# Layer norm reciprocal standard deviation: GpSimd pow replaced by a ScalarE square root and a VectorE reciprocal, with the matching semaphores and constants

A Trainium2 kernel in raw Bass, reviewed for correctness before it was run.

## The reference

~~~python
import math
import jax, jax.numpy as jnp
from jax import lax
import numpy as np
D_MODEL = 1024
BATCH = 1
SEQ = 1024
DEPTH = 2
CHUNK = 64
N_META = 16
DA_HEADS = 4
DA_HEAD_DIM = 64
DA_QK_W = DA_HEADS * 2 * DA_HEAD_DIM
DA_V_W = DA_HEADS * 2 * DA_HEAD_DIM
SW_HEADS = 8
SW_KV_HEADS = 2
SW_GROUP = SW_HEADS // SW_KV_HEADS
SW_HEAD_DIM = 64
SW_Q_W = SW_HEADS * SW_HEAD_DIM
SW_KV_W = SW_KV_HEADS * SW_HEAD_DIM
WINDOW = 128
WIN_CHUNKS = WINDOW // CHUNK
N_BUCKETS = 32
MAX_DISTANCE = 128
N_BIAS_HEADS = DA_HEADS + SW_HEADS
D_FF = ((8 * D_MODEL // 3 + 255) // 256) * 256
OFF_AK = DA_QK_W
OFF_AV = 2 * DA_QK_W
OFF_BQ = OFF_AV + DA_V_W
OFF_BK = OFF_BQ + SW_Q_W
OFF_BV = OFF_BK + SW_KV_W
OFF_GA = OFF_BV + SW_KV_W
OFF_GB = OFF_GA + D_MODEL
D_IN = OFF_GB + D_MODEL
ALPHA = (2 * DEPTH) ** 0.25
BETA = (8 * DEPTH) ** -0.25
LN_EPS = 1e-5
RMS_EPS = 1e-5
Q_BLOCK = 128
NEG_INF = -1e30
kernel_name = 'hybrid_diffattn_swa_sinks_streaming_encoder'
def layer_norm(x, g, b):
    xf = x.astype(jnp.float32)
    mu = jnp.mean(xf, -1, keepdims=True)
    var = jnp.mean(jnp.square(xf - mu), -1, keepdims=True)
    return ((xf - mu) * lax.rsqrt(var + LN_EPS) * g + b).astype(x.dtype)
def rel_bucket(rel):
    half = N_BUCKETS // 2
    max_exact = half // 2
    base = jnp.where(rel > 0, half, 0)
    n = jnp.abs(rel)
    nf = jnp.maximum(n, 1).astype(jnp.float32)
    large = max_exact + (jnp.log(nf / max_exact) / math.log(MAX_DISTANCE / max_exact)
                         * (half - max_exact)).astype(jnp.int32)
    large = jnp.minimum(large, half - 1)
    return base + jnp.where(n < max_exact, n, large)
def diff_attention(aq, ak, av, pos, chunk, table, lam, lam_init, subln_g):
    B, L = aq.shape[0], aq.shape[1]
    q = aq.reshape(B, L, DA_HEADS, 2, DA_HEAD_DIM) * (DA_HEAD_DIM ** -0.5)
    k = ak.reshape(B, L, DA_HEADS, 2, DA_HEAD_DIM)
    v = av.reshape(B, L, DA_HEADS, 2 * DA_HEAD_DIM)
    def attend(args):
        qb, qpos, qchunk = args
        s = jnp.einsum('bqhmd,bkhmd->bhmqk', qb, k).astype(jnp.float32)
        bias = table[rel_bucket(pos[None, :] - qpos[:, None])]
        s = s + jnp.transpose(bias, (2, 0, 1)).astype(jnp.float32)[None, :, None]
        visible = chunk[None, :] <= qchunk[:, None]
        s = jnp.where(visible, s, NEG_INF)
        p = jax.nn.softmax(s, axis=-1)
        a = p[:, :, 0] - lam * p[:, :, 1]
        return jnp.einsum('bhqk,bkhe->bqhe', a.astype(v.dtype), v)
    o_meta = attend((q[:, :N_META], pos[:N_META], chunk[:N_META]))
    nb = (L - N_META) // Q_BLOCK
    qr = q[:, N_META:].reshape(B, nb, Q_BLOCK, DA_HEADS, 2, DA_HEAD_DIM).swapaxes(0, 1)
    pr = pos[N_META:].reshape(nb, Q_BLOCK)
    cr = chunk[N_META:].reshape(nb, Q_BLOCK)
    o_real = lax.map(attend, (qr, pr, cr))
    o_real = o_real.swapaxes(0, 1).reshape(B, L - N_META, DA_HEADS, 2 * DA_HEAD_DIM)
    o = jnp.concatenate([o_meta, o_real], axis=1)
    of = o.astype(jnp.float32)
    of = of * lax.rsqrt(jnp.mean(jnp.square(of), -1, keepdims=True) + RMS_EPS)
    o = (of * subln_g * (1.0 - lam_init)).astype(av.dtype)
    return o.reshape(B, L, DA_V_W)
def head_bias(table, qpos, kpos):
    b = table[rel_bucket(kpos[:, None, :] - qpos[:, :, None])]
    n, qn, kn = b.shape[0], b.shape[1], b.shape[2]
    return jnp.transpose(b, (0, 3, 1, 2)).reshape(n, SW_KV_HEADS, SW_GROUP, qn, kn).astype(jnp.float32)
def gqa_sink_attend(q, k, v, bias, valid, sink):
    s = jnp.einsum('bnqkgd,bnskd->bnkgqs', q, k).astype(jnp.float32) + bias[None]
    s = jnp.where(valid[None, :, None, None], s, NEG_INF)
    sk = sink.astype(jnp.float32)[None, None, :, :, None, None]
    m = jnp.maximum(jnp.max(s, -1, keepdims=True), sk)
    p = jnp.exp(s - m)
    p = p / (jnp.sum(p, -1, keepdims=True) + jnp.exp(sk - m))
    return jnp.einsum('bnkgqs,bnskd->bnqkgd', p.astype(v.dtype), v)
def window_keys(kc, km):
    nc = kc.shape[1]
    kpad = jnp.concatenate([jnp.zeros_like(kc[:, :WIN_CHUNKS - 1]), kc], axis=1)
    wins = jnp.concatenate([kpad[:, w:w + nc] for w in range(WIN_CHUNKS)], axis=2)
    meta = jnp.broadcast_to(km[:, None], (kc.shape[0], nc) + km.shape[1:])
    return jnp.concatenate([meta, wins], axis=2)
def swa_sinks(bq, bk, bv, pos, table, sinks):
    B, L = bq.shape[0], bq.shape[1]
    q = bq.reshape(B, L, SW_KV_HEADS, SW_GROUP, SW_HEAD_DIM) * (SW_HEAD_DIM ** -0.5)
    k = bk.reshape(B, L, SW_KV_HEADS, SW_HEAD_DIM)
    v = bv.reshape(B, L, SW_KV_HEADS, SW_HEAD_DIM)
    sink = sinks.reshape(SW_KV_HEADS, SW_GROUP)
    pm = pos[:N_META][None]
    o_m = gqa_sink_attend(q[:, None, :N_META], k[:, None, :N_META], v[:, None, :N_META],
                          head_bias(table, pm, pm), jnp.ones((1, 1, N_META), bool), sink)
    nc = (L - N_META) // CHUNK
    qc = q[:, N_META:].reshape(B, nc, CHUNK, SW_KV_HEADS, SW_GROUP, SW_HEAD_DIM)
    kc = k[:, N_META:].reshape(B, nc, CHUNK, SW_KV_HEADS, SW_HEAD_DIM)
    vc = v[:, N_META:].reshape(B, nc, CHUNK, SW_KV_HEADS, SW_HEAD_DIM)
    kw = window_keys(kc, k[:, :N_META])
    vw = window_keys(vc, v[:, :N_META])
    qpos = pos[N_META:].reshape(nc, CHUNK)
    win_chunk = jnp.arange(nc)[:, None] - (WIN_CHUNKS - 1) + jnp.arange(WIN_CHUNKS)[None, :]
    win_pos = N_META + (win_chunk[:, :, None] * CHUNK + jnp.arange(CHUNK)[None, None, :]).reshape(nc, WIN_CHUNKS * CHUNK)
    kpos = jnp.concatenate([jnp.broadcast_to(pos[:N_META][None], (nc, N_META)), win_pos], axis=1)
    valid = jnp.concatenate([jnp.ones((nc, N_META), bool), jnp.repeat(win_chunk >= 0, CHUNK, axis=1)], axis=1)
    o_r = gqa_sink_attend(qc, kw, vw, head_bias(table, qpos, kpos), valid[:, None, :], sink)
    return jnp.concatenate([o_m.reshape(B, N_META, SW_Q_W), o_r.reshape(B, L - N_META, SW_Q_W)], axis=1)
def hybrid_layer(x, pos, chunk, rel_bias, w_in, lq1, lk1, lq2, lk2, subln_g, sinks,
                 w_pa, w_pb, w_out, ln1_g, ln1_b, w_ffn_in, w_ffn_out, ln2_g, ln2_b, lam_init):
    h = jnp.einsum('bld,de->ble', x, w_in)
    aq, ak, av, bq, bk, bv, ga, gb = jnp.split(
        h, [OFF_AK, OFF_AV, OFF_BQ, OFF_BK, OFF_BV, OFF_GA, OFF_GB], axis=-1)
    lam = (jnp.exp(jnp.sum(lq1.astype(jnp.float32) * lk1.astype(jnp.float32)))
           - jnp.exp(jnp.sum(lq2.astype(jnp.float32) * lk2.astype(jnp.float32))) + lam_init)
    ya = jnp.einsum('ble,ed->bld', diff_attention(aq, ak, av, pos, chunk, rel_bias[:, :DA_HEADS],
                                                  lam, lam_init, subln_g), w_pa)
    yb = jnp.einsum('ble,ed->bld', swa_sinks(bq, bk, bv, pos, rel_bias[:, DA_HEADS:], sinks), w_pb)
    merged = jax.nn.sigmoid(ga) * ya + jax.nn.sigmoid(gb) * yb
    mix = jnp.einsum('bld,de->ble', merged, w_out)
    x = layer_norm(ALPHA * x + mix, ln1_g, ln1_b)
    gu = jnp.einsum('bld,df->blf', x, w_ffn_in)
    g, u = jnp.split(gu, [D_FF], axis=-1)
    f = jnp.einsum('blf,fd->bld', jax.nn.silu(g) * u, w_ffn_out)
    return layer_norm(ALPHA * x + f, ln2_g, ln2_b)
def setup_inputs(seed: int = 0) -> dict:
    key = jax.random.key(seed)
    ks = jax.random.split(key, 24)
    def nrm(k, shape, scale):
        return jax.random.normal(k, shape, jnp.float32) * scale
    return {
        'x': nrm(ks[0], (BATCH, SEQ, D_MODEL), 1.0),
        'meta_tokens': nrm(ks[1], (N_META, D_MODEL), 1.0),
        'ln_in_g': 1.0 + nrm(ks[2], (D_MODEL,), 0.05),
        'ln_in_b': nrm(ks[3], (D_MODEL,), 0.05),
        'rel_bias': nrm(ks[4], (N_BUCKETS, N_BIAS_HEADS), 0.5),
        'w_in': nrm(ks[5], (DEPTH, D_MODEL, D_IN), D_MODEL ** -0.5),
        'lambda_q1': nrm(ks[6], (DEPTH, DA_HEAD_DIM), 0.1),
        'lambda_k1': nrm(ks[7], (DEPTH, DA_HEAD_DIM), 0.1),
        'lambda_q2': nrm(ks[8], (DEPTH, DA_HEAD_DIM), 0.1),
        'lambda_k2': nrm(ks[9], (DEPTH, DA_HEAD_DIM), 0.1),
        'subln_g': 1.0 + nrm(ks[10], (DEPTH, 2 * DA_HEAD_DIM), 0.05),
        'sinks': nrm(ks[11], (DEPTH, SW_HEADS), 0.5),
        'w_proj_a': nrm(ks[12], (DEPTH, DA_V_W, D_MODEL), BETA * DA_V_W ** -0.5),
        'w_proj_b': nrm(ks[13], (DEPTH, SW_Q_W, D_MODEL), BETA * SW_Q_W ** -0.5),
        'w_out': nrm(ks[14], (DEPTH, D_MODEL, D_MODEL), BETA * D_MODEL ** -0.5),
        'ln1_g': 1.0 + nrm(ks[15], (DEPTH, D_MODEL), 0.05),
        'ln1_b': nrm(ks[16], (DEPTH, D_MODEL), 0.05),
        'w_ffn_in': nrm(ks[17], (DEPTH, D_MODEL, 2 * D_FF), D_MODEL ** -0.5),
        'w_ffn_out': nrm(ks[18], (DEPTH, D_FF, D_MODEL), BETA * D_FF ** -0.5),
        'ln2_g': 1.0 + nrm(ks[19], (DEPTH, D_MODEL), 0.05),
        'ln2_b': nrm(ks[20], (DEPTH, D_MODEL), 0.05),
    }
def reference(x, meta_tokens, ln_in_g, ln_in_b, rel_bias, w_in, lambda_q1, lambda_k1,
              lambda_q2, lambda_k2, subln_g, sinks, w_proj_a, w_proj_b, w_out, ln1_g, ln1_b,
              w_ffn_in, w_ffn_out, ln2_g, ln2_b):
    B = x.shape[0]
    meta = jnp.broadcast_to(meta_tokens[None].astype(x.dtype), (B, N_META, D_MODEL))
    h = layer_norm(jnp.concatenate([meta, x], axis=1), ln_in_g, ln_in_b)
    L = h.shape[1]
    pos = jnp.arange(L, dtype=jnp.int32)
    chunk = jnp.where(pos < N_META, 0, 1 + (pos - N_META) // CHUNK)
    for l in range(DEPTH):
        lam_init = 0.8 - 0.6 * math.exp(-0.3 * l)
        h = hybrid_layer(h, pos, chunk, rel_bias, w_in[l], lambda_q1[l], lambda_k1[l],
                         lambda_q2[l], lambda_k2[l], subln_g[l], sinks[l], w_proj_a[l],
                         w_proj_b[l], w_out[l], ln1_g[l], ln1_b[l], w_ffn_in[l], w_ffn_out[l],
                         ln2_g[l], ln2_b[l], lam_init)
    return h[:, N_META:]
_drawn_inputs = setup_inputs
def setup_inputs(seed=0):
    import zlib
    import numpy as np
    out = dict(_drawn_inputs(seed))
    spreads = {}
    factors = {'meta_tokens': 2.742,
     'lambda_q1': 64.0,
     'lambda_k1': 8.0,
     'lambda_q2': 8.0,
     'lambda_k2': 8.0,
     'subln_g': 8.0,
     'sinks': 35.375}
    for name, (base, spread) in spreads.items():
        noise = np.random.default_rng([zlib.crc32(name.encode()), seed]).standard_normal(out[name].shape)
        drawn = base * np.exp(spread * noise) if base else spread * noise
        out[name] = __import__('jax').numpy.asarray(drawn.astype(out[name].dtype))
    for name, factor in factors.items():
        out[name] = (out[name] * factor).astype(out[name].dtype)
    return out
~~~

## The kernel before

This version passed the check below.

Parts that the change does not touch are left out, as marked.

~~~python
import math
import numpy as np
import concourse.bass as bass
from concourse import mybir
F32 = mybir.dt.float32
F32R = mybir.dt.float32r
ALU = mybir.AluOpType
ACT = mybir.ActivationFunctionType
P = 128
DEPTH = 2
D = 1024
KT = D // P
META = 16
SEQ = 1024
TOK = META + SEQ
CHUNK = 64
DA_HEADS, SW_HEADS, SW_KV = 4, 8, 2
HD = 64
D_FF = 2816
FT = D_FF // P
FGROUPS = (8, 8, 6)
ALPHA = (2 * DEPTH) ** 0.25
LN_EPS = 1e-5
RMS_EPS = 1e-5
NEG = -1e30
N_BUCKETS, MAX_DISTANCE = 32, 128
N_BIAS = DA_HEADS + SW_HEADS
CH = [(0, 348), (348, 346), (694, 346)]
NCH = len(CH)
CW = 348
V_SLABS = 7
DA_SLABS = 8
SW_SLABS = 3
M_SLABS = 3 * KT
O_SLABS = KT
S_DA = V_SLABS
S_SW = S_DA + DA_SLABS
S_M = S_SW + SW_SLABS
S_O = S_M + M_SLABS
S_F = S_O + O_SLABS
SLABS = S_F + sum(2 * n + KT for n in FGROUPS)
TILES = 1 + SEQ // P
Q0 = [0] + [META + P * t for t in range(TILES - 1)]
NQ = [META] + [P] * (TILES - 1)
HEADS = DA_HEADS + SW_HEADS // SW_KV
BOFF = TOK - 1
BW = TOK + P
WOFF, WW = 2 * P + META, 3 * P + META
DCOL = TOK - P
SWD, SWF, SWD1, SWN, SWW = 64, 192, 208, 336, 352
SWP = 64
PC_LAM, PC_SUB, PC_SINK, PC_G1, PC_B1, PC_G2, PC_B2 = 0, 1, 2, 10, 18, 26, 34
NPAR = 42
# ... lines 54 to 85 left out
G_DA, G_M = 3 * S_DA, 3 * S_M
G_O = G_M + 12 * KT
G_F = G_O + 3 * O_SLABS
GR = Groups(3 * SLABS + 3 * KT, range(G_DA, G_M))
# ... lines 90 to 112 left out
TRB = [0]
# ... lines 114 to 149 left out
def ln_steps():
    return [(c if c < NCH else None, c - 1 if c else None) for c in range(NCH + 1)]
def bucket_onehot():
    half, exact = N_BUCKETS // 2, N_BUCKETS // 4
# ... lines 154 to 159 left out
def build(nc, xT, wst, par, lnin, lamv, table, onehot, eye, outT):
    def sem(name):
        return nc.alloc_semaphore(name)
# ... lines 163 to 190 left out
    T, _ = place("T", [P, 2, TOK])
    swb, _ = place("swb", [P, 2, 2, SWW])
    acc, _ = place("acc", [P, TOK])
    scr, _ = place("scr", [P, 6 * CW])
    scr_at = top[0] - 4 * 6 * CW
    pr2, o = place("pr2", [P, 2, TOK], at=scr_at)
    assert o <= top[0]
    pr = [pr01[:, 0], pr01[:, 1], pr2[:, :]]
    ident, _ = place("ident", [P, P])
    ones, _ = place("ones", [P, P])
    parb, _ = place("parb", [P, DEPTH, NPAR])
    cur, _ = place("cur", [P, NPAR])
    lng, _ = place("lng", [P, 2 * KT])
    stat, _ = place("stat", [P, 3, 16])
    lams, _ = place("lams", [P, DEPTH, 2])
    cst, _ = place("cst", [P, CW])
    assert top[0] <= 229344, top[0]
    SQ, VAR, RSTD, HALF = 0, 4 * CW, 5 * CW, 3 * CW
    scb = [nc.alloc_psum_tensor(f"scores{m}", [P, 2 * 512], F32) for m in range(2)]
    bank = [scb[b // 2][:, 512 * (b % 2):512 * (b % 2) + 512] for b in range(4)]
    bank += [nc.alloc_psum_tensor(f"bank{i}", [P, 512], F32)[:, :] for i in range(4, 8)]
    TB, OB = bank[6], bank[7]
    turning = [bank[6], bank[5]]
    brows = nc.dram_tensor("brows", [N_BIAS, BW], F32, kind="Internal").ap()
    drep = nc.dram_tensor("drep", [DA_HEADS, P, BW], F32, kind="Internal").ap()
    wrep = nc.dram_tensor("wrep", [SW_HEADS, P, WW], F32, kind="Internal").ap()
    raw_landed = [sem("raw_landed0"), sem("raw_landed1")]
    whi_ready, wlo_ready, group_ready = sem("whi_ready"), sem("wlo_ready"), sem("group_ready")
    bank_free = [sem(f"bank_free{i}") for i in range(6)]
    vtr_ready, vtr_used = sem("vtr_ready"), sem("vtr_used")
    bias_landed = [sem("bias_landed0"), sem("bias_landed1")]
    sbias_landed = [sem("sbias_landed0"), sem("sbias_landed1")]
    scores_ready, scores_used, part_max, nmx_ready = (
        sem("scores_ready"), sem("scores_used"), sem("part_max"), sem("nmx_ready"))
    exp_ready, sink_exp, den_ready, recip_ready, coef_ready, a_ready = (
        sem("exp_ready"), sem("sink_exp"), sem("den_ready"), sem("recip_ready"), sem("coef_ready"),
        sem("a_ready"))
    tr_ready, tr_evac, av_ready, sq_o, ms_ready, rms_ready, o_ready = (
        sem("tr_ready"), sem("tr_evac"), sem("av_ready"), sem("sq_o"), sem("ms_ready"), sem("rms_ready"),
        sem("o_ready"))
    at_clear, pad_ready, cur_ready = sem("at_clear"), sem("pad_ready"), sem("cur_ready")
    ghi_ready, g_ready, merged = sem("ghi_ready"), sem("g_ready"), sem("merged")
    hhi_ready, h_ready, y_ready = sem("hhi_ready"), sem("h_ready"), sem("y_ready")
    acc_done, mean_ready, xc_ready, sq_ready, sq_summed, var_ready, rstd_ready = (
        sem("acc_done"), sem("mean_ready"), sem("xc_ready"), sem("sq_ready"), sem("sq_summed"), sem("var_ready"),
        sem("rstd_ready"))
    xn_ready, xf_ready, xhi_ready, x_ready = sem("xn_ready"), sem("xf_ready"), sem("xhi_ready"), sem("x_ready")
    in_landed, par_landed, brow_landed, rep_landed, out_landed = (
        sem("in_landed"), sem("par_landed"), sem("brow_landed"), sem("rep_landed"), sem("out_landed"))
    cst_ready, lam_sum, lam_exp, lam_ready, brow_psum, brow_ready, mask_ready = (
        sem("cst_ready"), sem("lam_sum"), sem("lam_exp"), sem("lam_ready"), sem("brow_psum"), sem("brow_ready"),
        sem("mask_ready"))
    pe_waits, dve_waits, pool_waits = sem("pe_waits"), sem("dve_waits"), sem("pool_waits")
    BACC = 1 + NCH * KT
    MACC = 1 + NCH * (KT - 1)
    block = nc.Block()
    block.__enter__()
    @block.sync
    def _(sp):
        for dst, src in ((ident, eye), (parb, par), (lng, lnin), (tab, table), (oh, onehot)):
            sp.dma_start(dst[:], src).then_inc(par_landed, 16)
        sp.dma_start(lamb[:], lamv.partition_broadcast(P)).then_inc(par_landed, 16)
        for c0, cw in CH:
            sp.dma_start(y[:, :, c0:c0 + cw], xT[:, :, c0:c0 + cw]).then_inc(in_landed, 16)
        sp.dma_start(wraw[:, 0], wst[0]).then_inc(raw_landed[0], 16)
# ... lines 256 to 275 left out
    def _(pe):
        X, G = (xhi, xlo), (ghi, glo)
        for primed in (group_ready, scores_ready, tr_ready):
            pe.sem_inc(primed, 1)
        def group(src, k0, nk, slot, c, g, tiles=None):
            _, b, uses = g
            c0, cw = CH[c]
            pe.wait_ge(bank_free[b], past(uses))
            hi, lo = src
            for k in range(k0, k0 + nk):
# ... lines 286 to 288 left out
                for n, (w, x) in enumerate(((whi, hi), (whi, lo), (wlo, hi))):
                    mm = pe.matmul(bank[b][:, 0:cw], w[:, slot, k], x[:, k, c0:c0 + cw],
                                   start=(k == k0 and n == 0), stop=(k == k0 + nk - 1 and n == 2))
            mm.then_inc(group_ready, 1)
        def layer_norm(n):
            def mean(c):
                c0, cw = CH[c]
                pe.wait_ge(acc_done, at_least(n * BACC + (MACC + c + 1)))
                if c:
                    pe.wait_ge(xc_ready, at_least(n * 24 + 8 * c))
                pe.matmul(OB[:, 0:cw], ones[:, :], acc[:, c0:c0 + cw], start=True, stop=True) \
                    .then_inc(mean_ready, 1)
            mean(0)
            for c, (_, cw) in enumerate(CH):
                for k in range(KT):
                    e = 8 * c + k
                    if k == KT - 1 and c + 1 < NCH:
                        mean(c + 1)
                    pe.wait_ge(sq_ready, at_least(n * 24 + (e + 1)))
                    if k == 0 and c:
                        pe.wait_ge(var_ready, at_least(n * 3 + c))
                    pe.matmul(TB[:, 0:cw], ones[:, :], scr[:, SQ + (e % 4) * CW:SQ + (e % 4) * CW + cw],
                              start=(k == 0), stop=(k == KT - 1)).then_inc(sq_summed, 1)
        def scores(L, hh, i, reg):
            q0, nq, qp = Q0[i], NQ[i], hh % 2
            t = tile(L, hh, i, reg)
            kp = qp if is_da(hh) else 0
            for m in range(2):
                rows = slice(HD * m, HD * m + HD)
                q = Q[rows, qp, q0:q0 + nq]
                if t.c or m:
                    pe.wait_ge(scores_used, past(t * 2 + (m - 1)))
                    if i == 0:
# ... lines 322 to 350 left out
        def transposes(L, st, n, reg):
# ... lines 352 to 355 left out
            else:
                pe.wait_ge(exp_ready, at_least(t * 2 + 2))
            if not is_da(hh) and i >= 2:
                pe.wait_ge(pad_ready, at_least(Lin(1, [(L, 1)])))
            for b0 in range(0, len(bl), 4):
# ... lines 361 to 405 left out
                        if c == 0:
                            pe.wait_ge(wlo_ready, at_least(slabn(L, s, 4, reg) + 1))
                        group(X, 0, KT, s % 2, c, fill_group(L, hh, so, c, reg))
                if n >= 1:
                    out_transpose(L, st, n - 1, reg)
                if 0 <= n < len(st):
                    values(L, st, n, reg)
        pe.wait_ge(par_landed, 96)
        for j, (c0, cw) in enumerate(((0, 512), (512, 512), (1024, BW - 1024))):
            mm = pe.matmul(bank[j][0:N_BIAS, 0:cw], tab[:, :], oh[:, c0:c0 + cw], start=True, stop=True)
        mm.then_inc(brow_psum, 1)
        pe.wait_ge(brow_ready, 1)
        pe.wait_ge(cst_ready, 2)
        layer_norm(Lin(0))
        with pe.Fori(0, DEPTH) as L:
            for s in range(V_SLABS):
                pe.wait_ge(wlo_ready, at_least(slabn(L, s) + 1))
                for c in range(NCH):
                    group(X, 0, KT, s % 2, c, GR.at(L, 3 * s + c), Lin(0, [(L, 48)]) if s == 0 else None)
                if 1 <= s <= 5:
                    v = s - 1
                    for c in range(NCH):
                        _, b, uses = GR.at(L, 3 * v + c)
                        pe.wait_ge(bank_free[b], past(uses + 1))
                    for b in range(3):
# ... lines 431 to 447 left out
            with pe.Fori(0, KT // 2) as m:
                for r in range(2):
                    for gate in range(2):
                        s = S_M + 3 * r + gate
                        pe.wait_ge(wlo_ready, at_least(slabn(L, s, 6, m) + 1))
                        for c in range(NCH):
                            group(X, 0, KT, s % 2, c, GR.at(L, G_M + 12 * r + 3 * gate + c, 24, m))
                    s = S_M + 3 * r + 2
                    pe.wait_ge(wlo_ready, at_least(slabn(L, s, 6, m) + 1))
                    for c in range(NCH):
                        if r == 0:
                            pe.wait_ge(g_ready, at_least(Lin(8 * c + 8, [(L, 48)])))
                        for ab in range(2):
                            group(G, 4 * ab, 4, s % 2, c, GR.at(L, G_M + 12 * r + 6 + 2 * c + ab, 24, m))
            with pe.Fori(0, O_SLABS // 2) as m:
                for r in range(2):
                    pe.wait_ge(wlo_ready, at_least(slabn(L, S_O + r, 2, m) + 1))
                    for c in range(NCH):
                        if r == 0:
                            pe.wait_ge(g_ready, at_least(Lin(24 + 8 * c + 8, [(L, 48)])))
# ... lines 468 to 470 left out
            for n in FGROUPS:
                with pe.Fori(0, n) as t:
                    for r in range(2):
                        pe.wait_ge(wlo_ready, at_least(slabn(L, s + r, 2, t) + 1))
                        for c in range(NCH):
                            group(X, 0, KT, (s + r) % 2, c, GR.at(L, g + 3 * r + c, 6, t),
                                  Lin(24, [(L, 48)]) if hs == 0 and r == 0 else None)
                s, g, hs = s + 2 * n, g + 6 * n, hs + n
                pe.wait_ge(h_ready, past(Lin(3 * hs, [(L, 3 * FT)])))
                pe.sem_inc(pe_waits, 1)
                with pe.Fori(0, KT // 2) as m:
                    for r in range(2):
                        pe.wait_ge(wlo_ready, at_least(slabn(L, s + r, 2, m) + 1))
                        for c in range(NCH):
                            group(G, 0, n, (s + r) % 2, c, GR.at(L, g + 3 * r + c, 6, m))
                s, g = s + KT, g + 3 * KT
            layer_norm(Lin(2, [(L, 2)]))
    @block.scalar
    def _(act):
# ... lines 490 to 496 left out
        def evac(g, dst, c, func=ACT.Copy, scale=1.0):
            count, b, _ = g
            act.wait_ge(group_ready, past(count + 1))
            act.activation(dst, bank[b][:, 0:CH[c][1]], func, scale=scale).then_inc(bank_free[b], 1)
        def layer_norm(n, gb, k0):
            for c, d in ln_steps():
                if c is not None:
                    c0, cw = CH[c]
                    for k in range(KT):
                        e = 8 * c + k
                        act.wait_ge(xc_ready, at_least(n * 24 + (e + 1)))
                        if e >= 4:
                            act.wait_ge(sq_summed, at_least(n * 24 + (e - 3)))
                        act.activation(scr[:, SQ + (e % 4) * CW:SQ + (e % 4) * CW + cw], y[:, k, c0:c0 + cw],
                                       ACT.Square).then_inc(sq_ready, 1)
                if d is not None:
                    c0, cw = CH[d]
                    for k in range(KT):
                        act.wait_ge(xf_ready, at_least(n * 24 + (8 * d + k + 1)))
                        act.activation(xhi[:, k, c0:c0 + cw], y[:, k, c0:c0 + cw], ACT.Copy).then_inc(xhi_ready, 1)
        def load_bias(buf, h):
            for p0, c0, c1 in ((0, 0, TOK - CHUNK), (CHUNK, TOK - CHUNK, TOK)):
                src = bass.AP(tensor=drep.tensor, offset=h * (P * BW) + (p0 * (BW - 1) + BOFF - DCOL + c0),
                              ap=[[BW - 1, P - p0], [1, c1 - c0]])
                act.dma_start(T[p0:P, buf, c0:c1], src).then_inc(bias_landed[buf], 16)
        def load_window_bias(j):
            for p0, p1, c0, w, d0 in ((0, CHUNK, 0, CHUNK, -CHUNK),
                                      (0, P, SWD, CHUNK, 0), (CHUNK, P, SWD + CHUNK, CHUNK, CHUNK),
# ... lines 525 to 530 left out
        def exps(L, hh, i, reg):
# ... lines 532 to 534 left out
            for m in range(2):
                nmx = stat[0:nq, par, 2 + m:3 + m]
                act.activation(pr[par][0:nq, m, c0:c1], pr[par][0:nq, m, c0:c1], ACT.Exp, bias=nmx,
                               accum_out=stat[0:nq, par, 4 + m:5 + m]).then_inc(exp_ready, 1)
            if not is_da(hh):
                act.activation(stat[0:nq, par, 6:8], stat[0:nq, par, 6:8], ACT.Exp).then_inc(sink_exp, 1)
        def attention(L, hhs, reg):
            st = steps(hhs)
            for n in range(-2, len(st) + 1):
                if n + 2 < len(st) and st[n + 2][1] == 0:
                    hh = st[n + 2][0]
                    act.wait_ge(scores_used, past(tile(L, hh, 0, reg) * 2))
                    if is_da(hh):
                        load_bias((hh + 1) % 2, reg * 2 + 1 if hh == 0 else reg * (-2) + 2)
                    elif hh < HEADS - 1:
                        load_window_bias(hh + 1 - DA_HEADS)
                if n >= 1 and is_da(st[n - 1][0]):
                    hh, i = st[n - 1]
                    par, nq = ppar(hh, i), NQ[i]
# ... lines 554 to 583 left out
                if 0 <= n < len(st):
                    hh, i = st[n]
                    for so, c in fill(hh, i):
                        s, nxt = fill_slab(hh) + so, hh + 1
                        g = fill_group(L, hh, so, c, reg)
                        c0, cw = CH[c]
                        if c == 0:
                            next_hi(L, s, g, 4, reg)
                            act.wait_ge(scores_ready, past(tile(L, hh, 0, reg) * 2))
                        evac(g, (Q, K)[so][:, nxt % 2, c0:c0 + cw], c, scale=(0.125, 1.0)[so])
        for primed in (*bank_free, tr_evac):
            act.sem_inc(primed, 1)
        act.wait_ge(lam_sum, 2 * DEPTH)
        act.activation(lams[:, :, :], lams[:, :, :], ACT.Exp).then_inc(lam_exp, 1)
        split_hi(Lin(0), 0, 16)
        act.wait_ge(mask_ready, 2)
        act.wait_ge(rep_landed, 16 * N_BIAS)
        load_bias(0, 0)
        act.wait_ge(cst_ready, 2)
        act.wait_ge(par_landed, 96)
        layer_norm(Lin(0), lng, 0)
        with act.Fori(0, DEPTH) as L:
            act.wait_ge(scores_used, past(Lin(0, [(L, 2 * HEADS * TILES)])))
            load_window_bias(0)
            for s in range(V_SLABS):
                next_hi(L, s, GR.at(L, 3 * s))
                for c in range(NCH):
                    c0, cw = CH[c]
                    g = GR.at(L, 3 * s + c)
                    if s < 5:
                        if c == 0 and s:
                            act.wait_ge(vtr_ready, at_least(Lin(3 * s, [(L, 15)])))
                        evac(g, pr[0][:, 0, c0:c0 + cw], c)
# ... lines 617 to 622 left out
            with act.Fori(0, KT // 2) as m:
                for r in range(2):
                    for gate in range(2):
                        s, g = S_M + 3 * r + gate, G_M + 12 * r + 3 * gate
                        next_hi(L, s, GR.at(L, g, 24, m), 6, m)
                        act.wait_ge(merged, past(Lin(3 * r, [(L, 24), (m, 6)])))
                        for c, (c0, cw) in enumerate(CH):
                            evac(GR.at(L, g + c, 24, m), scr[:, HALF * gate + c0:HALF * gate + c0 + cw], c, ACT.Sigmoid)
                    next_hi(L, S_M + 3 * r + 2, GR.at(L, G_M + 12 * r + 6, 24, m), 6, m)
            with act.Fori(0, O_SLABS // 2) as m:
# ... lines 633 to 636 left out
            for n in FGROUPS:
                with act.Fori(0, n) as t:
                    next_hi(L, s, GR.at(L, g, 6, t), 2, t)
                    act.wait_ge(hhi_ready, past(Lin(3 * hs, [(L, 3 * FT), (t, 3)])))
                    for c, (c0, cw) in enumerate(CH):
                        evac(GR.at(L, g + c, 6, t), scr[:, c0:c0 + cw], c, ACT.Silu)
                    next_hi(L, s + 1, GR.at(L, g + 3, 6, t), 2, t)
                s, g, hs = s + 2 * n, g + 6 * n, hs + n
# ... lines 645 to 649 left out
    @block.vector
    def _(dve):
        def layer_norm(n, gb, k0):
            for c, d in ln_steps():
                if c is not None:
                    c0, cw = CH[c]
                    dve.wait_ge(mean_ready, at_least(n * 3 + (c + 1)))
                    for k in range(KT):
                        dve.tensor_tensor(y[:, k, c0:c0 + cw], y[:, k, c0:c0 + cw], OB[:, 0:cw], ALU.subtract) \
                            .then_inc(xc_ready, 1)
                if d is not None:
                    c0, cw = CH[d]
                    dve.wait_ge(sq_summed, at_least(n * 24 + 8 * (d + 1)))
                    dve.tensor_scalar(scr[:, VAR:VAR + cw], TB[:, 0:cw], LN_EPS, None, ALU.add).then_inc(var_ready, 1)
                    rstd = scr[:, RSTD:RSTD + cw]
                    dve.wait_ge(rstd_ready, at_least(n * 3 + (d + 1)))
                    dve.wait_ge(sq_ready, at_least(n * 24 + (8 * d + 8)))
                    for k in range(KT):
                        dve.scalar_tensor_tensor(out=y[:, k, c0:c0 + cw], in0=y[:, k, c0:c0 + cw],
                                                 scalar=gb[:, k0 + k:k0 + k + 1], in1=rstd, op0=ALU.mult,
                                                 op1=ALU.mult).then_inc(xn_ready, 1)
                    for k in range(KT):
                        dve.wait_ge(xn_ready, at_least(n * 24 + (8 * d + k + 1)))
                        dve.tensor_scalar(y[:, k, c0:c0 + cw], y[:, k, c0:c0 + cw],
                                          gb[:, k0 + KT + k:k0 + KT + k + 1], None, ALU.add).then_inc(xf_ready, 1)
        def output(L, st, n, reg):
            hh, i = st[n]
            t, par, nq = tile(L, hh, i, reg), ppar(hh, i), NQ[i]
# ... lines 678 to 689 left out
        def combine(L, hh, i, reg):
# ... lines 691 to 695 left out
            if not is_da(hh):
                s = sw_tile(L, hh, i)
                dve.wait_ge(sink_exp, at_least(s + 1))
                dve.tensor_tensor(st(4, 6), st(4, 6), st(6, 8), ALU.add).then_inc(den_ready, 1)
                dve.wait_ge(den_ready, at_least(s + 1))
            dve.reciprocal(st(8, 10), st(4, 6)).then_inc(recip_ready, 1)
            dve.wait_ge(recip_ready, at_least(t + 1))
            if is_da(hh):
# ... lines 704 to 707 left out
                dve.scalar_tensor_tensor(out=p[0], in0=p[1], scalar=st(9, 10), in1=p[0], op0=ALU.mult,
                                         op1=ALU.add).then_inc(a_ready, 1)
        def score_tile(L, st, n, reg):
            hh, i = st[n]
            t, par, nq, q0 = tile(L, hh, i, reg), ppar(hh, i), NQ[i], Q0[i]
            dve.wait_ge(tr_ready, past(p_transposed(L, st, n - 3, reg) + batches(*st[n - 3]) if n >= 3
                                       else transposed(L, *st[0], reg)))
            if i == 0 and is_da(hh):
                dve.wait_ge(bias_landed[hh], at_least(Lin(32, [(L, 64), (reg, 32)])))
            elif i == 0:
                dve.wait_ge(sbias_landed[hh % 2], at_least(Lin(112 * ((hh - DA_HEADS) // 2 + 1), [(L, 224)])))
            for m in range(2):
                dve.wait_ge(scores_ready, past(t * 2 + (m + 1)))
                dve.sem_inc(dve_waits, 1)
                if is_da(hh):
                    w, b0 = q0 + nq, DCOL - q0
                    bias = lambda a, b: T[0:nq, hh % 2, b0 + a:b0 + b]
                    first = min(w, 1024)
                    last = w <= 1024
                    mx = stat[0:nq, par, m:m + 1]
                    ins = dve.tensor_tensor_reduce(pr[par][0:nq, m, 0:first], scb[m][0:nq, 0:first], bias(0, first),
                                                   1.0, -3.0e38, ALU.add, ALU.max,
                                                   mx if last else stat[0:nq, par, 14 + m:15 + m])
                    if not last:
# ... lines 732 to 737 left out
                        ins = dve.tensor_tensor_reduce(pr[par][0:nq, m, first:w],
                                                       bank[4][0:nq, META * m:META * m + w - first],
                                                       bias(first, w), 1.0, stat[0:nq, par, 14 + m:15 + m],
                                                       ALU.add, ALU.max, mx)
                else:
                    sink = PC_SINK + hh - DA_HEADS + 4 * m
                    c0, c1 = p_cols(hh, i)
                    b0 = SWD1 if i == 1 else c0 - SWP
                    ins = dve.tensor_tensor_reduce(pr[par][0:nq, m, c0:c1], scb[m][0:nq, c0 - SWP:c1 - SWP],
                                                   swb[0:nq, hh % 2, m, b0:b0 + c1 - c0], 1.0,
                                                   cur[0:nq, sink:sink + 1], ALU.add, ALU.max,
                                                   stat[0:nq, par, m:m + 1])
                ins.then_inc(scores_used, 1)
# ... lines 751 to 755 left out
        def attention(L, hhs, reg):
            st = steps(hhs)
            for n in range(-2, len(st) + 1):
                if 0 <= n + 1 < len(st) and is_da(st[n + 1][0]):
                    combine(L, *st[n + 1], reg)
                if n >= 1:
                    output(L, st, n - 1, reg)
                if 0 <= n < len(st) and not is_da(st[n][0]):
                    combine(L, *st[n], reg)
                if n + 2 < len(st):
                    score_tile(L, st, n + 2, reg)
        for primed in (hhi_ready, scores_used, o_ready, vtr_used):
            dve.sem_inc(primed, 1)
        dve.memset(ones[:, :], 1.0 / D).then_inc(cst_ready, 1)
        dve.memset(cst[:, :], -0.5).then_inc(cst_ready, 1)
        dve.wait_ge(par_landed, 96)
        for l in range(DEPTH):
            for a in range(2):
                dve.tensor_tensor_reduce(lamj[:, :], lamb[:, l, 2 * a, :], lamb[:, l, 2 * a + 1, :], 1.0, 0.0,
                                         ALU.mult, ALU.add, lams[:, l, a:a + 1]).then_inc(lam_sum, 1)
                dve.wait_ge(lam_sum, 2 * l + a + 1)
        dve.wait_ge(lam_exp, 1)
        for l in range(DEPTH):
            lam_init = 0.8 - 0.6 * math.exp(-0.3 * l)
            dve.tensor_tensor(parb[:, l, PC_LAM:PC_LAM + 1], lams[:, l, 1:2], lams[:, l, 0:1], ALU.subtract) \
                .then_inc(lam_ready, 1)
            dve.wait_ge(lam_ready, 3 * l + 1)
            dve.tensor_scalar(parb[:, l, PC_LAM:PC_LAM + 1], parb[:, l, PC_LAM:PC_LAM + 1], -lam_init, None,
                              ALU.add).then_inc(lam_ready, 1)
            dve.tensor_scalar(parb[:, l, PC_SUB:PC_SUB + 1], parb[:, l, PC_SUB:PC_SUB + 1], 1.0 - lam_init, None,
                              ALU.mult).then_inc(lam_ready, 1)
# ... lines 787 to 791 left out
        with dve.Fori(0, DEPTH) as L:
# ... lines 793 to 808 left out
            dve.wait_ge(tr_evac, past(transposed(L, HEADS, 0)))
            for c, (c0, cw) in enumerate(CH):
                for k in range(KT):
                    dve.tensor_copy(ghi[:, k, c0:c0 + cw], y[:, k, c0:c0 + cw]).then_inc(ghi_ready, 1)
# ... lines 813 to 816 left out
            with dve.Fori(0, KT // 2) as m:
                for r in range(2):
                    for c, (c0, cw) in enumerate(CH):
                        for ab in range(2):
                            _, gb, gu = GR.at(L, G_M + 12 * r + 3 * ab + c, 24, m)
                            dve.wait_ge(bank_free[gb], past(gu + 1))
                            count, b, _ = GR.at(L, G_M + 12 * r + 6 + 2 * c + ab, 24, m)
                            dve.wait_ge(group_ready, past(count + 1))
                            gate = scr[:, HALF * ab + c0:HALF * ab + c0 + cw]
                            dve.tensor_tensor(gate, gate, bank[b][:, 0:cw], ALU.mult).then_inc(bank_free[b], 1)
            dve.wait_ge(group_ready, past(GR.at(L, G_O)[0]))
# ... lines 828 to 833 left out
            with dve.Fori(0, O_SLABS // 2) as m:
                for r in range(2):
                    for c, (c0, cw) in enumerate(CH):
# ... lines 837 to 840 left out
                        dve.scalar_tensor_tensor(out=yk, in0=hk.bitcast(F32), scalar=ALPHA, in1=bank[b][:, 0:cw],
                                                 op0=ALU.mult, op1=ALU.add).then_inc(bank_free[b], 1)
                        dve.wait_ge(bank_free[b], past(uses + 1))
                        dve.scalar_tensor_tensor(out=yk, in0=lk.bitcast(F32), scalar=ALPHA, in1=yk, op0=ALU.mult,
                                                 op1=ALU.add).then_inc(y_ready, 1)
            layer_norm(Lin(1, [(L, 2)]), cur, PC_G1)
            s, g, hs = S_F, G_F, 0
            for n in FGROUPS:
                with dve.Fori(0, n) as t:
                    dve.wait_ge(h_ready, past(Lin(3 * hs, [(L, 3 * FT), (t, 3)])))
                    for c, (c0, cw) in enumerate(CH):
                        _, gb, gu = GR.at(L, g + c, 6, t)
                        dve.wait_ge(bank_free[gb], past(gu + 1))
                        count, b, uses = GR.at(L, g + 3 + c, 6, t)
                        hf = scr[:, HALF + c0:HALF + c0 + cw]
                        dve.wait_ge(group_ready, past(count + 1))
                        dve.tensor_tensor(hf, scr[:, c0:c0 + cw], bank[b][:, 0:cw], ALU.mult).then_inc(bank_free[b], 1)
                        dve.wait_ge(bank_free[b], past(uses + 1))
                        dve.tensor_copy(ghi[:, bass.ds(t, 1), c0:c0 + cw].rearrange("p a q -> p (a q)"), hf) \
                            .then_inc(hhi_ready, 1)
                s, g, hs = s + 2 * n, g + 6 * n, hs + n
                with dve.Fori(0, KT // 2) as m:
                    for r in range(2):
                        for c, (c0, cw) in enumerate(CH):
                            count, b, _ = GR.at(L, g + 3 * r + c, 6, m)
                            yk = y[:, bass.ds(m * 2 + r, 1), c0:c0 + cw].rearrange("p a q -> p (a q)")
                            dve.wait_ge(group_ready, past(count + 1))
                            dve.scalar_tensor_tensor(out=yk, in0=yk, scalar=ALPHA if hs == n else 1.0,
                                                     in1=bank[b][:, 0:cw], op0=ALU.mult,
                                                     op1=ALU.add).then_inc(bank_free[b], 1)
                s, g = s + KT, g + 3 * KT
            layer_norm(Lin(2, [(L, 2)]), cur, PC_G2)
    @block.gpsimd
    def _(pool):
# ... lines 875 to 879 left out
            split_lo(slabn(L, s + 1, per, reg), (s + 1) % 2)
        def clear_acc(n):
            if n.t:
                pool.wait_ge(mean_ready, at_least(n * 3))
                pool.sem_inc(pool_waits, 1)
            pool.memset(acc[:, :], 0.0).then_inc(acc_done, 1)
        def add_y(n, src, e, c, per=0, reg=None):
            c0, cw = CH[c]
            prev = n * BACC + (1 + e)
            pool.wait_ge(acc_done, at_least(Lin(prev.c, prev.t + tuple(term(reg, per)))))
            pool.tensor_tensor(acc[:, c0:c0 + cw], acc[:, c0:c0 + cw], src, ALU.add).then_inc(acc_done, 1)
        def layer_norm(n):
            def rstd(d):
                cw = CH[d][1]
                pool.wait_ge(var_ready, at_least(n * 3 + (d + 1)))
                pool.tensor_tensor(scr[:, RSTD:RSTD + cw], scr[:, VAR:VAR + cw], cst[:, 0:cw], ALU.pow) \
                    .then_inc(rstd_ready, 1)
            rstd(0)
            for d, (c0, cw) in enumerate(CH):
                for k in range(KT):
                    pool.wait_ge(xhi_ready, at_least(n * 24 + (8 * d + k + 1)))
                    pool.tensor_tensor(xlo[:, k, c0:c0 + cw], y[:, k, c0:c0 + cw],
                                       xhi[:, k, c0:c0 + cw].bitcast(F32), ALU.subtract).then_inc(x_ready, 1)
                    if k == 3 and d + 1 < NCH:
                        rstd(d + 1)
        def attention(L, hhs, reg):
            st = steps(hhs)
            for n in range(-2, len(st) + 1):
                if n >= 1 and is_da(st[n - 1][0]):
                    hh, i = st[n - 1]
                    par, nq, d = ppar(hh, i), NQ[i], da_tile(L, hh, i, reg)
                    pool.wait_ge(sq_o, at_least(d + 1))
                    pool.sem_inc(pool_waits, 1)
                    pool.tensor_scalar(stat[0:nq, par, 11:12], stat[0:nq, par, 10:11], 1.0 / P, RMS_EPS, ALU.mult,
                                       ALU.add).then_inc(ms_ready, 1)
                    pool.wait_ge(ms_ready, at_least(d + 1))
                    pool.tensor_tensor(stat[0:nq, par, 12:13], stat[0:nq, par, 11:12], cst[0:nq, 0:1], ALU.pow) \
                        .then_inc(rms_ready, 1)
                if 0 <= n < len(st):
                    hh, i = st[n]
                    for so, c in fill(hh, i):
                        if c == 0:
                            next_lo(L, fill_slab(hh) + so, 4, reg)
        for primed in (merged, h_ready):
            pool.sem_inc(primed, 1)
        pool.memset(T[:, :, TOK - CHUNK:TOK], NEG).then_inc(mask_ready, 1)
        pool.memset(swb[:, :, :, :], NEG).then_inc(mask_ready, 1)
        pool.wait_ge(cst_ready, 2)
        clear_acc(Lin(0))
        split_lo(Lin(0), 0)
        for k in range(KT):
            for c, (c0, cw) in enumerate(CH):
                if k == 0:
                    pool.wait_ge(in_landed, 16 * NCH)
                add_y(Lin(0), y[:, k, c0:c0 + cw], 3 * k + c, c)
        layer_norm(Lin(0))
        pool.wait_ge(lam_ready, 3 * DEPTH)
        with pool.Fori(0, DEPTH) as L:
            pool.tensor_copy(cur[:, :], parb[:, bass.ds(L, 1), :].rearrange("p a n -> p (a n)")).then_inc(cur_ready, 1)
            for s in range(V_SLABS):
# ... lines 940 to 950 left out
            with pool.Fori(0, KT // 2) as m:
                for r in range(2):
                    for j in range(3):
                        next_lo(L, S_M + 3 * r + j, 6, m)
                    for c, (c0, cw) in enumerate(CH):
                        for ab in range(2):
                            _, b, uses = GR.at(L, G_M + 12 * r + 6 + 2 * c + ab, 24, m)
                            pool.wait_ge(bank_free[b], past(uses + 1))
                        yk = y[:, bass.ds(m * 2 + r, 1), c0:c0 + cw].rearrange("p a q -> p (a q)")
                        pool.tensor_tensor(yk, scr[:, c0:c0 + cw], scr[:, HALF + c0:HALF + c0 + cw],
                                           ALU.add).then_inc(merged, 1)
            for c, (c0, cw) in enumerate(CH):
                for k in range(KT):
                    pool.wait_ge(ghi_ready, at_least(Lin(24 + 8 * c + k + 1, [(L, 48)])))
# ... lines 965 to 967 left out
            with pool.Fori(0, O_SLABS // 2) as m:
                for r in range(2):
                    next_lo(L, S_O + r, 2, m)
                    for c, (c0, cw) in enumerate(CH):
                        pool.wait_ge(y_ready, at_least(Lin(3 * r + c + 1, [(L, 24), (m, 6)])))
                        yk = y[:, bass.ds(m * 2 + r, 1), c0:c0 + cw].rearrange("p a q -> p (a q)")
# ... lines 974 to 977 left out
            for n in FGROUPS:
                with pool.Fori(0, n) as t:
                    next_lo(L, s, 2, t)
                    next_lo(L, s + 1, 2, t)
                    for c, (c0, cw) in enumerate(CH):
                        pool.wait_ge(hhi_ready, past(Lin(3 * hs + c + 1, [(L, 3 * FT), (t, 3)])))
                        gh, gl = (z[:, bass.ds(t, 1), c0:c0 + cw].rearrange("p a q -> p (a q)") for z in (ghi, glo))
# ... lines 985 to 1032 left out
def kernel(x, meta_tokens, ln_in_g, ln_in_b, rel_bias, w_in, lambda_q1, lambda_k1, lambda_q2, lambda_k2,
# ... lines 1034 to 1056 left out
    aps = {k: nc.dram_tensor(k, v.shape, mybir.dt.from_np(v.dtype), kind="ExternalInput").ap()
           for k, v in arrays.items()}
    outT = nc.dram_tensor("outT", (P, KT, SEQ), F32, kind="ExternalOutput").ap()
# ... lines 1060 to 1064 left out
~~~

## The change

The layer norm used to add epsilon on VectorE and raise the variance to the power -0.5 on GpSimd, one pass over each token chunk. The change has ScalarE read the summed squares straight from PSUM and take `ACT.Sqrt` with epsilon as its bias. VectorE then takes the reciprocal into the same `RSTD` columns. This removes the GpSimd hop from the norm's critical path and lets the constant tile shrink from `CW` columns to two.

~~~diff
--- before.py
+++ after.py
@@ -202,11 +202,11 @@
     cur, _ = place("cur", [P, NPAR])
     lng, _ = place("lng", [P, 2 * KT])
     stat, _ = place("stat", [P, 3, 16])
     lams, _ = place("lams", [P, DEPTH, 2])
-    cst, _ = place("cst", [P, CW])
+    cst, _ = place("cst", [P, 2])
     assert top[0] <= 229344, top[0]
-    SQ, VAR, RSTD, HALF = 0, 4 * CW, 5 * CW, 3 * CW
+    SQ, STD, RSTD, HALF = 0, 4 * CW, 5 * CW, 3 * CW
     scb = [nc.alloc_psum_tensor(f"scores{m}", [P, 2 * 512], F32) for m in range(2)]
     bank = [scb[b // 2][:, 512 * (b % 2):512 * (b % 2) + 512] for b in range(4)]
     bank += [nc.alloc_psum_tensor(f"bank{i}", [P, 512], F32)[:, :] for i in range(4, 8)]
     TB, OB = bank[6], bank[7]
@@ -230,10 +230,10 @@
         sem("o_ready"))
     at_clear, pad_ready, cur_ready = sem("at_clear"), sem("pad_ready"), sem("cur_ready")
     ghi_ready, g_ready, merged = sem("ghi_ready"), sem("g_ready"), sem("merged")
     hhi_ready, h_ready, y_ready = sem("hhi_ready"), sem("h_ready"), sem("y_ready")
-    acc_done, mean_ready, xc_ready, sq_ready, sq_summed, var_ready, rstd_ready = (
-        sem("acc_done"), sem("mean_ready"), sem("xc_ready"), sem("sq_ready"), sem("sq_summed"), sem("var_ready"),
+    acc_done, mean_ready, xc_ready, sq_ready, sq_summed, std_ready, rstd_ready = (
+        sem("acc_done"), sem("mean_ready"), sem("xc_ready"), sem("sq_ready"), sem("sq_summed"), sem("std_ready"),
         sem("rstd_ready"))
     xn_ready, xf_ready, xhi_ready, x_ready = sem("xn_ready"), sem("xf_ready"), sem("xhi_ready"), sem("x_ready")
     in_landed, par_landed, brow_landed, rep_landed, out_landed = (
         sem("in_landed"), sem("par_landed"), sem("brow_landed"), sem("rep_landed"), sem("out_landed"))
@@ -305,9 +305,9 @@
                     if k == KT - 1 and c + 1 < NCH:
                         mean(c + 1)
                     pe.wait_ge(sq_ready, at_least(n * 24 + (e + 1)))
                     if k == 0 and c:
-                        pe.wait_ge(var_ready, at_least(n * 3 + c))
+                        pe.wait_ge(std_ready, at_least(n * 3 + c))
                     pe.matmul(TB[:, 0:cw], ones[:, :], scr[:, SQ + (e % 4) * CW:SQ + (e % 4) * CW + cw],
                               start=(k == 0), stop=(k == KT - 1)).then_inc(sq_summed, 1)
         def scores(L, hh, i, reg):
             q0, nq, qp = Q0[i], NQ[i], hh % 2
@@ -414,9 +414,9 @@
         for j, (c0, cw) in enumerate(((0, 512), (512, 512), (1024, BW - 1024))):
             mm = pe.matmul(bank[j][0:N_BIAS, 0:cw], tab[:, :], oh[:, c0:c0 + cw], start=True, stop=True)
         mm.then_inc(brow_psum, 1)
         pe.wait_ge(brow_ready, 1)
-        pe.wait_ge(cst_ready, 2)
+        pe.wait_ge(cst_ready, 3)
         layer_norm(Lin(0))
         with pe.Fori(0, DEPTH) as L:
             for s in range(V_SLABS):
                 pe.wait_ge(wlo_ready, at_least(slabn(L, s) + 1))
@@ -508,8 +508,13 @@
                         if e >= 4:
                             act.wait_ge(sq_summed, at_least(n * 24 + (e - 3)))
                         act.activation(scr[:, SQ + (e % 4) * CW:SQ + (e % 4) * CW + cw], y[:, k, c0:c0 + cw],
                                        ACT.Square).then_inc(sq_ready, 1)
+                    act.wait_ge(sq_summed, at_least(n * 24 + 8 * (c + 1)))
+                    if c:
+                        act.wait_ge(rstd_ready, at_least(n * 3 + c))
+                    act.activation(scr[:, STD:STD + cw], TB[:, 0:cw], ACT.Sqrt, bias=cst[:, 1:2]) \
+                        .then_inc(std_ready, 1)
                 if d is not None:
                     c0, cw = CH[d]
                     for k in range(KT):
                         act.wait_ge(xf_ready, at_least(n * 24 + (8 * d + k + 1)))
@@ -598,9 +603,9 @@
         split_hi(Lin(0), 0, 16)
         act.wait_ge(mask_ready, 2)
         act.wait_ge(rep_landed, 16 * N_BIAS)
         load_bias(0, 0)
-        act.wait_ge(cst_ready, 2)
+        act.wait_ge(cst_ready, 3)
         act.wait_ge(par_landed, 96)
         layer_norm(Lin(0), lng, 0)
         with act.Fori(0, DEPTH) as L:
             act.wait_ge(scores_used, past(Lin(0, [(L, 2 * HEADS * TILES)])))
@@ -658,11 +663,11 @@
                         dve.tensor_tensor(y[:, k, c0:c0 + cw], y[:, k, c0:c0 + cw], OB[:, 0:cw], ALU.subtract) \
                             .then_inc(xc_ready, 1)
                 if d is not None:
                     c0, cw = CH[d]
-                    dve.wait_ge(sq_summed, at_least(n * 24 + 8 * (d + 1)))
-                    dve.tensor_scalar(scr[:, VAR:VAR + cw], TB[:, 0:cw], LN_EPS, None, ALU.add).then_inc(var_ready, 1)
+                    dve.wait_ge(std_ready, at_least(n * 3 + (d + 1)))
                     rstd = scr[:, RSTD:RSTD + cw]
+                    dve.reciprocal(rstd, scr[:, STD:STD + cw]).then_inc(rstd_ready, 1)
                     dve.wait_ge(rstd_ready, at_least(n * 3 + (d + 1)))
                     dve.wait_ge(sq_ready, at_least(n * 24 + (8 * d + 8)))
                     for k in range(KT):
                         dve.scalar_tensor_tensor(out=y[:, k, c0:c0 + cw], in0=y[:, k, c0:c0 + cw],
@@ -766,9 +771,10 @@
                     score_tile(L, st, n + 2, reg)
         for primed in (hhi_ready, scores_used, o_ready, vtr_used):
             dve.sem_inc(primed, 1)
         dve.memset(ones[:, :], 1.0 / D).then_inc(cst_ready, 1)
-        dve.memset(cst[:, :], -0.5).then_inc(cst_ready, 1)
+        dve.memset(cst[:, 0:1], -0.5).then_inc(cst_ready, 1)
+        dve.memset(cst[:, 1:2], LN_EPS).then_inc(cst_ready, 1)
         dve.wait_ge(par_landed, 96)
         for l in range(DEPTH):
             for a in range(2):
                 dve.tensor_tensor_reduce(lamj[:, :], lamb[:, l, 2 * a, :], lamb[:, l, 2 * a + 1, :], 1.0, 0.0,
@@ -888,21 +894,13 @@
             prev = n * BACC + (1 + e)
             pool.wait_ge(acc_done, at_least(Lin(prev.c, prev.t + tuple(term(reg, per)))))
             pool.tensor_tensor(acc[:, c0:c0 + cw], acc[:, c0:c0 + cw], src, ALU.add).then_inc(acc_done, 1)
         def layer_norm(n):
-            def rstd(d):
-                cw = CH[d][1]
-                pool.wait_ge(var_ready, at_least(n * 3 + (d + 1)))
-                pool.tensor_tensor(scr[:, RSTD:RSTD + cw], scr[:, VAR:VAR + cw], cst[:, 0:cw], ALU.pow) \
-                    .then_inc(rstd_ready, 1)
-            rstd(0)
             for d, (c0, cw) in enumerate(CH):
                 for k in range(KT):
                     pool.wait_ge(xhi_ready, at_least(n * 24 + (8 * d + k + 1)))
                     pool.tensor_tensor(xlo[:, k, c0:c0 + cw], y[:, k, c0:c0 + cw],
                                        xhi[:, k, c0:c0 + cw].bitcast(F32), ALU.subtract).then_inc(x_ready, 1)
-                    if k == 3 and d + 1 < NCH:
-                        rstd(d + 1)
         def attention(L, hhs, reg):
             st = steps(hhs)
             for n in range(-2, len(st) + 1):
                 if n >= 1 and is_da(st[n - 1][0]):
@@ -923,9 +921,9 @@
         for primed in (merged, h_ready):
             pool.sem_inc(primed, 1)
         pool.memset(T[:, :, TOK - CHUNK:TOK], NEG).then_inc(mask_ready, 1)
         pool.memset(swb[:, :, :, :], NEG).then_inc(mask_ready, 1)
-        pool.wait_ge(cst_ready, 2)
+        pool.wait_ge(cst_ready, 3)
         clear_acc(Lin(0))
         split_lo(Lin(0), 0)
         for k in range(KT):
             for c, (c0, cw) in enumerate(CH):
~~~

## The check

The check is the build for the chip, then a run in the instruction-level simulator with its race detector on. The run must end, and the outputs must be finite and agree with the reference within bounds. The ways it can end:

A. it passes
B. a data race: two accesses to the same memory (SBUF, PSUM or DRAM) that nothing orders, a PSUM bank conflict among them
C. a semaphore race: a wait that different increments can meet, or an increment or clear that is not ordered with a wait and can change what the wait sees
D. deadlock or hang: instructions wait on each other for ever, whether the build finds the cycle, the simulator stops, or the run times out
E. NaN or inf turns up in an output or on the way
F. wrong values: finite, but they differ from the reference by more than the check allows
G. a read of memory that was never written or still holds another tile's data, or an access out of bounds
H. the build refuses the kernel: no space, an operand or instruction that the hardware rules do not allow, or a check of the builder such as low-precision accumulation
I. the chip stops the program with an error

## The review, before the run

**TB (bank 6).** The reader moves from VectorE to ScalarE.
- The read follows the last matmul of the chunk through `act.wait_ge(sq_summed, at_least(n * 24 + 8 * (c + 1)))`.
- The next chunk's first matmul waits on `pe.wait_ge(std_ready, at_least(n * 3 + c))`, so PE cannot restart the bank during the read.
- After chunk 2, PE uses bank 6 again only in the V transposes, attention or the next norm. It has by then waited on `x_ready`, which follows this chain: Sqrt, `std_ready`, reciprocal, `xf_ready`, `xhi_ready`, GpSimd's `xlo`.
- VectorE's concurrent reads are of `OB`, bank 7, so no two engines meet in one bank.

**STD columns (4·CW to 5·CW).** ScalarE writes them and VectorE's reciprocal reads them after `std_ready >= 3n+d+1`.
- Overwriting for c = 1 and 2 waits on `rstd_ready >= 3n+c`, which the reciprocal of chunk c-1 raises.
- For c = 0 of the next norm there is no such wait. ScalarE has already waited for all 24 `xf_ready` of this norm, the last eight of which come after the third reciprocal.

**RSTD columns.** VectorE now writes and reads them.
- It waits on its own `rstd_ready` before the multiply.
- The eight `xn_ready` waits before the bias adds retire every reader before the next reciprocal.

**Other users of `scr`.** The ranges are `SQ` 0–1392, `STD` 1392–1740 and `RSTD` 1740–2088. `HALF` data occupies 1044–2084, and `pr2` occupies 2080 columns.
- GpSimd's reads of gates and `hf` precede the accumulator sums through the merge and h chains. `acc_done`, `mean_ready` and `xc_ready` follow, and both new writers come after those.
- After a norm, GpSimd has seen all `xhi_ready`, and VectorE has seen `std_ready`, `rstd_ready` and `xn_ready`. Reuse as `pr2` or for pads is therefore ordered.
- VectorE no longer waits on `sq_summed`, but ScalarE does before Sqrt, so PE's reads of `SQ` are still covered transitively.

**Deadlock trace, n = 0.** This is the place that deserves the least trust, because ScalarE now blocks inside the chunk loop, ahead of its `xhi` copies.
1. VectorE finishes xc 1–8. ScalarE squares chunk 0 while PE sums k = 0–6, issues `mean(1)` (needs `xc_ready` 8), then sums k = 7.
2. `sq_summed` is 8, so Sqrt 0 runs and `std_ready` becomes 1.
3. VectorE does xc 9–16 on `mean_ready` 2, then reciprocal 0 (`rstd_ready` 1), then xf 1–8.
4. ScalarE squares chunk 1. PE's first matmul needs `std_ready` 1, which is met.
5. `sq_summed` reaches 16. Sqrt 1 needs `rstd_ready` 1, which needs only xc 9–16 and `std_ready` 1. Nothing waits on the delayed `xhi` copies of chunk 0 except GpSimd's `xlo`.
6. Chunk 2 repeats this. The tail step has only d = 2, with `std_ready` 3.

**Counts.** Each norm adds 3 to `std_ready` (ScalarE alone), 3 to `rstd_ready` (VectorE alone, GpSimd's increments removed) and 24 to `sq_summed`. The thresholds at `n * 3` and `n * 24` match for n = 0, 1+2L and 2+2L. None of these three semaphores has two incrementing engines.

**Constants.** `cst_ready` now gets three increments, all from VectorE memsets. PE, ScalarE and GpSimd wait for 3 before their uses. The shown wide reads `cst[:, 0:cw]` are gone, attention reads only column 0, and Sqrt reads column 1. Both columns are written.

**Operand rules.** ScalarE may read PSUM, and a `[P, 1]` fp32 bias is already used in `exps`. The reciprocal is fp32, SBUF to SBUF. SBUF use falls. Sqrt adds table switches, which is a cost only.

**Numerics.** `ones` holds 1/D, so Sqrt sees var + 1e-5, strictly positive, and the reciprocal is finite. The Trainium skill's "ScalarE: Activation LUTs" page measures sqrt within 58 ULP, a few parts per million in the worst case.

**Residual doubt.** A use of the old names, or of the wide `cst`, in lines not shown. Every visible use has been converted.

Chances: A 0.91, B 0.025, C 0.01, D 0.02, E 0.005, F 0.015, G 0.005, H 0.008, I 0.002.

Forecast: A

## The result

The version passed the check.

## An earlier try

An earlier version of this change deadlocked:

~~~text
DeadlockException: Deadlock detected!
simulate(): machine quiescent with 47 timeline(s) still parked — deadlock:
  core 0 I-12199: parked on SemWait { wait: SyncWait { sync_type: semaphore, id: 152, ant_name: Some("xhi_ready"), wait_mode: sem_ge_imm, wait_value: Some(1), wait_reg: None }, receive_overhead_ns: 35 }
  core 0 I-12201: parked on DeviceAcquire { device: Engine { engine: Pool, component: WAIT_STAGE }, role: OTHER, parts: DeviceParts { mask: 65535, mode: 0 } }
  core 0 I-12203: parked on DeviceAcquire { device: Engine { engine: Pool, component: WAIT_STAGE }, role: OTHER, parts: DeviceParts { mask: 65535, mode: 0 } }
  core 0 I-12205: parked on DeviceAcquire { device: Engine { engine: Pool, component: WAIT_STAGE }, role: OTHER, parts: DeviceParts { mask: 65535, mode: 0 } }
  core 0 I-12207: parked on DeviceAcquire { device: Engine { engine: Pool, component: WAIT_STAGE }, role: OTHER, parts: DeviceParts { mask: 65535, mode: 0 } }
  core 0 I-12209: parked on DeviceAcquire { device: Engine { engine: Pool, component: WAIT_STAGE }, role: OTHER, parts: DeviceParts { mask: 65535, mode: 0 } }
[cut]
~~~

From that version to this one:

~~~diff
--- before.py
+++ after.py
@@ -503,25 +503,25 @@
                 if c is not None:
                     c0, cw = CH[c]
                     for k in range(KT):
                         e = 8 * c + k
                         act.wait_ge(xc_ready, at_least(n * 24 + (e + 1)))
                         if e >= 4:
                             act.wait_ge(sq_summed, at_least(n * 24 + (e - 3)))
                         act.activation(scr[:, SQ + (e % 4) * CW:SQ + (e % 4) * CW + cw], y[:, k, c0:c0 + cw],
                                        ACT.Square).then_inc(sq_ready, 1)
+                    act.wait_ge(sq_summed, at_least(n * 24 + 8 * (c + 1)))
+                    if c:
+                        act.wait_ge(rstd_ready, at_least(n * 3 + c))
+                    act.activation(scr[:, STD:STD + cw], TB[:, 0:cw], ACT.Sqrt, bias=cst[:, 1:2]) \
+                        .then_inc(std_ready, 1)
                 if d is not None:
                     c0, cw = CH[d]
-                    act.wait_ge(sq_summed, at_least(n * 24 + 8 * (d + 1)))
-                    if d:
-                        act.wait_ge(rstd_ready, at_least(n * 3 + d))
-                    act.activation(scr[:, STD:STD + cw], TB[:, 0:cw], ACT.Sqrt, bias=cst[:, 1:2]) \
-                        .then_inc(std_ready, 1)
                     for k in range(KT):
                         act.wait_ge(xf_ready, at_least(n * 24 + (8 * d + k + 1)))
                         act.activation(xhi[:, k, c0:c0 + cw], y[:, k, c0:c0 + cw], ACT.Copy).then_inc(xhi_ready, 1)
         def load_bias(buf, h):
             for p0, c0, c1 in ((0, 0, TOK - CHUNK), (CHUNK, TOK - CHUNK, TOK)):
                 src = bass.AP(tensor=drep.tensor, offset=h * (P * BW) + (p0 * (BW - 1) + BOFF - DCOL + c0),
                               ap=[[BW - 1, P - p0], [1, c1 - c0]])
                 act.dma_start(T[p0:P, buf, c0:c1], src).then_inc(bias_landed[buf], 16)
         def load_window_bias(j):
~~~

## Why

The shown run settles that this version passes. The earlier try shows which part of the change was fragile. The printed diff between the two changes only where `ACT.Sqrt` stands in ScalarE's `layer_norm`, so that position decides.

**The earlier order, counted in the first norm (n = 0).**
- `ln_steps` gives (0, None), (1, 0), (2, 1), (None, 2).
- In the earlier version Sqrt 0 was in the `d` part of the second step, after squares e = 8 to 15 of chunk 1.
- PE sums e = 0 to 7, which brings `sq_summed` to 8. At the ninth of these summing matmuls (e = 8) it executes `pe.wait_ge(std_ready, at_least(n * 3 + c))` with value 1.
- ScalarE passes squares 8 to 11, whose `sq_summed` waits are 5 to 8. Square 12 waits for `e - 3` = 9, the ninth matmul.
- In ScalarE's order Sqrt 0 comes after square 15. PE therefore waits for Sqrt 0, Sqrt 0 stands behind square 12, and square 12 waits for PE.

The printed report fits this. GpSimd is parked on `xhi_ready` with value 1, the first `xlo` wait of the first norm. GpSimd is a bystander: the first `xhi` copy stands behind Sqrt 0 on ScalarE. The excerpt is cut before any ScalarE or PE wait, so the cycle itself comes from counting the code.

**The order now.** Sqrt c comes directly after square 8c+7 and before square 8c+8.
- Its wait `sq_summed >= n * 24 + 8 * (c + 1)` needs squares already issued, for c > 0 the `std_ready` of Sqrt c-1, which stands earlier in ScalarE's stream, and in chunks 0 and 1 `mean(c + 1)`, which PE issues before k = 7.
- That mean needs `xc_ready` 8(c+1). VectorE raises it in the `c` part of its step, before it waits for `std_ready` in the `d` part.
- Sqrt 1 also waits for `rstd_ready` 1. Reciprocal 0 needs `mean_ready` 2 for the subtractions ahead of it, and `std_ready` 1. Both exist by then.
- Square 12 now finds `std_ready` already 1, so matmul nine can run. Square 20 and Sqrt 1 stand in the same relation.

**STD is one buffer for three chunks.** `act.wait_ge(rstd_ready, at_least(n * 3 + c))` holds Sqrt c until reciprocal c-1 has read it. Without that line Sqrt 1 is ordered after subtractions 9 to 16 but not after reciprocal 0, which follows them on VectorE. That would be a race (not run). Chunk 0 needs no such wait, because ScalarE has already waited for the previous norm's last `xf_ready`.

**TB.** Sqrt's read follows the chunk's last sum, and for chunks 1 and 2 PE restarts the bank only after `std_ready`. VectorE's subtractions read `OB`, another bank.

**Counts.** `std_ready` has one incrementing engine, ScalarE, three per norm. `rstd_ready` moved wholly from GpSimd to VectorE, also three. `cst_ready` rises to 3 and the visible waits ask for 3.

**Values.** `ones` is 1/D, so Sqrt sees the variance plus 1e-5, which is positive. A reciprocal of that root is, up to rounding and the accuracy of Sqrt, what `pow` with -0.5 gave.

The evidence does not show whether each wait is necessary, since no run with a single wait removed is printed. It gives no timing for the new path. Lines left out, including some later uses of bank 6 and `scr`, are covered only by the pass.

## On a chip

The pass does not show how the chip's table-based square root compares in accuracy. The Trainium skill's "ScalarE: Activation LUTs" page gives sqrt a loose generation budget of 65536 ULP and a measured worst case of 58 ULP on [1,2), so the variances seen here should be measured. The cost of switching activation table sets is described on that page; how many switches Sqrt adds here, and what they cost, was measured by nothing shown.

## The review in hindsight

The forecast of A was right. The deciding step was the n = 0 trace, and the review chose the right place to distrust: "ScalarE now blocks inside the chunk loop, ahead of its `xhi` copies." Steps 2 to 5 put Sqrt 0 before the squares of chunk 1 and show that reciprocal 0 depends on nothing later in ScalarE's stream. The earlier deadlock was in the same loop, with Sqrt 0 placed after those squares.

One gap is real, though harmless here. Step 4 says "ScalarE squares chunk 1. PE's first matmul needs `std_ready` 1, which is met." It does not count the four-slot ring wait `act.wait_ge(sq_summed, at_least(n * 24 + (e - 3)))`. At e = 12 that wait needs the ninth matmul, and this is the edge that closed the cycle in the earlier version. With it written out, the review would have shown why the position of Sqrt matters as well as that this position works.

## What to carry to other kernels

When work moves from one engine to another, place it in the new engine's instruction order. Then list every wait that stands ahead of it in that stream. If one of those waits needs a result that itself waits for the moved work, the engines on that cycle hang, as ScalarE and PE did in the earlier try. Count ring-buffer waits such as `e - 3` across the chunk boundary with real numbers, since in the earlier try the cycle appeared at the slot where the ring first needs a sum of the next chunk. The first parked wait in a deadlock report may belong to an engine outside the cycle.
